# A change to a kernel

A Trainium2 kernel in Tile. Each change is traced through the code before it is run; then its result is given, and at the end why.

## The inputs

From the reference program:

~~~python
D_MODEL = 1024
BATCH = 1
SEQ = 512
DEPTH = 2
CTX_LEN = 256
GRID_W = 64
N_BRANCH = 3
NA_HEADS = 8
NA_DH = 64
NA_KH = 8
NA_KW = 16
MLA_HEADS = 8
MLA_NOPE = 64
MLA_ROPE = 32
MLA_V = 64
MLA_Q_RANK = 384
MLA_KV_RANK = 256
MLA_QBLOCK = 128
LRU_W = 512
LRU_BLOCKS = 8
LRU_BS = LRU_W // LRU_BLOCKS
LRU_C = 8.0
CONV_W = 4
D_FF = 4 * D_MODEL
ROPE_BASE = 10000.0
EPS = 1e-6
NEG = -1e30
NA_WIDTH = NA_HEADS * NA_DH
MLA_WIDTH = MLA_HEADS * MLA_V
MLA_QK = MLA_NOPE + MLA_ROPE
SPLITS = (NA_WIDTH, NA_WIDTH, NA_WIDTH, MLA_Q_RANK, MLA_KV_RANK, MLA_ROPE, LRU_W, LRU_W, N_BRANCH * D_MODEL)
IN_COLS = sum(SPLITS)
kernel_name = "hybrid_na_mla_rglru_prefix_block"
~~~

The reference program's inputs, by name, type and shape:

~~~text
x: float32 [1, 512, 1024]
c: float32 [1, 1024]
ctx: float32 [1, 256, 1024]
c_ctx: float32 [1024]
w_mod: float32 [2, 1024, 6144]
b_mod: float32 [2, 6144]
g_mix: float32 [2, 1024]
g_mlp: float32 [2, 1024]
w_in: float32 [2, 1024, 6304]
na_q_gain: float32 [2, 64]
na_k_gain: float32 [2, 64]
na_rpb: float32 [2, 8, 15, 31]
mla_qa_gain: float32 [2, 384]
w_q_b: float32 [2, 384, 768]
mla_kva_gain: float32 [2, 256]
w_kv_b: float32 [2, 256, 1024]
mla_q_gain: float32 [2, 96]
mla_k_gain: float32 [2, 96]
lru_conv_w: float32 [2, 4, 512]
lru_conv_b: float32 [2, 512]
lru_wa: float32 [2, 2, 8, 64, 64]
lru_ba: float32 [2, 2, 512]
lru_wx: float32 [2, 2, 8, 64, 64]
lru_bx: float32 [2, 2, 512]
lru_lambda: float32 [2, 2, 512]
w_na_o: float32 [2, 512, 1024]
w_mla_o: float32 [2, 512, 1024]
w_lru_o: float32 [2, 512, 1024]
w_o: float32 [2, 1024, 1024]
w_ff1: float32 [2, 1024, 4096]
w_ff2: float32 [2, 4096, 1024]
~~~

## The kernel

This version passes the check below. Parts that the changes do not touch are left out, as marked.

~~~python
import math
from contextlib import ExitStack
import numpy as np
import concourse.bacc as _bacc
import concourse.bass as bass
import concourse.tile as tile
from concourse import mybir
from concourse._compat import with_exitstack
from concourse.bass_utils import run_bass_kernel_spmd
F32 = mybir.dt.float32
F32R = mybir.dt.float32r
BF16 = mybir.dt.bfloat16
I32 = mybir.dt.int32
AF = mybir.ActivationFunctionType
ALU = mybir.AluOpType
AX = mybir.AxisListType.X
D = 1024
LAT = 512
CTX = 256
TOK = LAT + CTX
ROWS = 8
COLS = 64
H = 8
KT = 8
LW = 512
EPS = 1e-6
NEG = -1e30
S_NQ, S_NK, S_NV, S_MQ, S_MKV, S_LU, S_LG, S_G = 0, 512, 1024, 1536, 1920, 2208, 2720, 3232
V_GMIX, V_GMLP, V_BMOD, V_CW, V_CB, V_BA, V_BX, V_LAM = 0, 8, 16, 64, 80, 84, 92, 100
V_QA, V_KVA, V_NAQ, V_NAK, V_MQN, V_MKN = 108, 111, 113, 114, 115, 116
NV = 117
NPG = 46
NRAW = 2
PE_COLS = tuple(range(8, 16))
ROPE_PERM = np.concatenate([np.arange(0, 8), np.arange(16, 24), np.arange(8, 16), np.arange(24, 32)])
def _cut(w, c0, m):
    k = w.shape[0]
    return w[:, c0:c0 + m].reshape(k // 128, 128, m).transpose(1, 0, 2)
# ... lines 39 to 54 left out
        return _cut(a["w_in"][i], key[2], 128)
    if kind == "tok":
        w = _cut(a["w_in"][i], key[2], key[3])[:, key[4]:key[4] + key[5]]
        if key[2] == S_MKV:
            w = np.concatenate([w[:, :, :256], w[:, :, 256:][:, :, ROPE_PERM]], axis=2)
        return w
    if kind == "qb":
        w = a["w_q_b"][i].reshape(384, H, 96)
        w = np.concatenate([w[:, :, :64], w[:, :, 64:][:, :, ROPE_PERM]], axis=2)
        w = w[:, 4 * key[2]:4 * key[2] + 4].reshape(384, 384)
        return _cut(w, 0, 384)[:, key[3]:key[3] + key[4]]
    if kind == "kvb":
        w = a["w_kv_b"][i].reshape(256, H, 128)[:, 4 * key[2]:4 * key[2] + 4]
        w = np.concatenate([w[:, :, :64].reshape(256, 256), w[:, :, 64:].reshape(256, 256)], axis=1)
        return _cut(w, 0, 512)
    if kind == "br":
        w = (a["w_na_o"], a["w_lru_o"], a["w_mla_o"])[key[2]][i]
        return np.concatenate([_cut(w, 256 * key[3], 128), _cut(w, 256 * key[3] + 128, 128)], axis=1)
    if kind == "o":
        return _cut(a["w_o"][i], 128 * key[2], 128)
    if kind == "ff1":
        return _cut(a["w_ff1"][i], 128 * key[2], 128)
    if kind == "ff2":
        return _cut(a["w_ff2"][i][1024 * key[2]:1024 * key[2] + 1024], 128 * key[3], 128)
    if kind == "lru":
        out = np.zeros((128, 2, 2, 2, 128), np.float32)
        for d in range(2):
            for g, w in enumerate((a["lru_wa"], a["lru_wx"])):
                for f in range(2):
                    for b in range(2):
                        out[64 * b:64 * b + 64, d, g, f, 64 * b:64 * b + 64] = w[i, d, 4 * key[2] + 2 * f + b]
        return out.reshape(128, 8, 128)
    raise KeyError(kind)
def _all_keys(depth):
    keys = []
    for i in range(depth):
        for c0, n in ((S_LU, 4), (S_LG, 4), (S_G, 24)):
            keys += [("in", i, c0 + 128 * j) for j in range(n)]
        for half in range(2):
            for base in (S_NK, S_NQ, S_NV):
                keys += [("tok", i, base + 256 * half, 256, 4 * p, 4) for p in range(2)]
            keys += [("qb", i, half, 0, 2), ("qb", i, half, 2, 1), ("kvb", i, half)]
        keys += [("tok", i, S_MQ, 384, 2 * p, 2) for p in range(4)]
        keys += [("tok", i, S_MKV, 288, k0, n) for k0, n in ((0, 3), (3, 3), (6, 2))]
        keys += [("lru", i, f) for f in range(2)]
        keys += [("br", i, b, m) for b in range(3) for m in range(4)]
        keys += [("o", i, m) for m in range(8)]
        keys += [("ff1", i, m) for m in range(32)]
        keys += [("ff2", i, c, m) for c in range(4) for m in range(8)]
    return keys
def _offsets(depth):
    off, at = {}, 0
    for k in _all_keys(depth):
        a, b = _page_shape(k)
        off[k] = at
        at += 128 * a * b
    return off, at
def _na_key_tiles(n):
    return {0: [0, 1], 1: [0, 1, 2], 2: [1, 2, 3], 3: [2, 3]}[n]
def _bias_layout():
    col = {}
    at = 0
    for n in range(4):
        col[n] = at
        at += 128 * len(_na_key_tiles(n))
    return col, at
@with_exitstack
def kernel_body(ctx: ExitStack, tc: tile.TileContext, A: dict, order: list, record: bool, tap=None):
    nc = tc.nc
    ctx.enter_context(tc.manual_schedule())
    depth = A["vec"].shape[0]
    woff, _ = _offsets(depth)
    act, dve, pool, pe = nc.scalar, nc.vector, nc.gpsimd, nc.tensor
    if tap is None:
        tap = lambda *a: None
    LA, LOOK = 4, 1
    MR2 = 2
    WM0 = "AD"
    GM1 = (99, 8)
    GMD = "AD"
    MR0 = 0.2
    GH = (6, 3)
    GR = (0.6, 1)
    YE = 'DDDDDDDD'
    ODE = 'PP'
    DF = (0, 1, 1, 1, 0, 1)
    LRE = 'PPPD'
    MR1 = 0.3
    MR3 = 0.3
    MR4 = 2
    NG0 = (2, 1)
    CM = 2
    SCE = "DPPPPPPP"
    SHE = "PPPPPPPP"
    LOE = "DDDDDDDD"
    C1 = 3
    C2 = 2
    S0 = 3
    TL0 = 6, 12, 5, "DPDPDPDP"
    TL1 = 8, 8, 2, "DDDPDDDP"
    TL4 = 4, 8, 4, "DPDPDPDP"
    TL5 = 8, 10, 2, "DDDDDDDD"
    TL2 = 8, 12, 5, "DPDPDPDP"
    TL3 = 12, 6, 3, "DDDDDDDD"
    SQ0 = None
    SQ1 = None
    ALT = ("AD", "PD")
    WOR = 1
    FFR = 1
    LDR = 1
    WOM = ('PD', 'alt')
    FFM = ('PD', 'alt')
    mark = getattr(tap, "mark", lambda *a: None)
    cst = ctx.enter_context(tc.tile_pool(name="cst", bufs=1))
    sml = ctx.enter_context(tc.tile_pool(name="sml", bufs=2))
    wp = ctx.enter_context(tc.tile_pool(name="wp", bufs=1))
    tp = ctx.enter_context(tc.tile_pool(name="tp", bufs=1))
    psp = ctx.enter_context(tc.tile_pool(name="psp", bufs=1, space=bass.MemoryType.PSUM))
    drp = ctx.enter_context(tc.tile_pool(name="drp", bufs=1, space=bass.MemoryType.DRAM))
    cnt = [0]
    def nm(s):
        cnt[0] += 1
        return f"{s}_{cnt[0]}"
    def pg(name, dt=F32):
        return tp.tile([128, TOK], dt, tag="t", bufs=NPG, name=nm(name))
    def ld(name):
        return tp.tile([128, TOK], F32, tag="ld", bufs=4, name=nm(name))
    def dps(name):
        return psp.tile([128, 1024], F32, tag="D", bufs=2, name=nm(name))
    def aps(name):
        return psp.tile([128, 512], F32, tag="A", bufs=4, name=nm(name))
    def small(name, shape, dt=F32, bufs=2):
        return sml.tile(shape, dt, tag=name, bufs=bufs, name=nm(name))
    class Stream:
        def __init__(self):
            self.nraw = self.nsp = self.nget = 0
            self.mode = "PD"
            self.raw, self.hl, self.low, self.defer = {}, {}, None, True
        def load(self, j):
            while self.nraw <= j and self.nraw < len(order):
                k = order[self.nraw]
                a, b = _page_shape(k)
                t = wp.tile([128, 1024], F32, tag="wr", bufs=NRAW, name=nm("wr"))[:, :a * b]
                nc.sync.dma_start(t, A["wst"][woff[k]:woff[k] + 128 * a * b].rearrange("(p n) -> p n", p=128))
                self.raw[self.nraw] = t
                self.nraw += 1
        def split(self, j):
            while self.nsp <= j and self.nsp < len(order):
                self.load(self.nsp)
                t = self.raw.pop(self.nsp)
                a, b = _page_shape(order[self.nsp])
                hi = wp.tile([128, 1024], F32R, tag="wh", bufs=8, name=nm("wh"))[:, :a * b]
                lo = wp.tile([128, 1024], F32R, tag="wh", bufs=8, name=nm("wl"))[:, :a * b]
                mode = self.mode if self.mode != "alt" else ALT[self.nsp % 2]
                if mode[0] == "A":
                    act.activation(hi, t, AF.Copy)
                else:
                    pool.tensor_scalar(hi, t, 1.0, 0.0, op0=ALU.mult, op1=ALU.add)
                self.flush()
                self.low = (dve if mode[1] == "D" else pool, lo, t, hi)
                if not self.defer:
                    self.flush()
                self.hl[self.nsp] = (hi.rearrange("p (a b) -> p a b", a=a), lo.rearrange("p (a b) -> p a b", a=a))
                self.nsp += 1
        def flush(self):
            if self.low is not None:
                eng, lo, t, hi = self.low
                eng.tensor_tensor(out=lo, in0=t, in1=hi, op=ALU.subtract)
                self.low = None
        def get(self, key):
            if record:
                order.append(key)
            assert order[self.nget] == key, (order[self.nget], key)
            self.split(self.nget)
            if self.nsp == self.nget + 1:
                self.flush()
            self.nget += 1
            return self.hl.pop(self.nget - 1)
        def ahead(self):
            if not record:
                self.split(self.nget + LOOK)
                self.load(self.nget + LOOK + 1)
    W = Stream()
    class Background:
        def __init__(self):
            self.q = []
            self.rate = 1.0
            self.credit = 0.0
        def add(self, g, front=False):
            self.q.insert(0, g) if front else self.q.append(g)
            return g
        def step(self):
            self.credit += self.rate
            while self.credit >= 1:
                self.credit -= 1
                while self.q:
                    if next(self.q[0], self) is self:
                        self.q.pop(0)
                    else:
                        break
        def finish(self, g):
            while g in self.q:
                for _ in self.q[0]:
                    pass
                self.q.pop(0)
            for _ in g:
                pass
    bg = Background()
    ident = cst.tile([128, 128], F32, name="ident")
    ones_f = cst.tile([128, 128], F32, name="ones_f")
    dve.memset(ones_f, 1.0)
    junk = cst.tile([128, TOK], BF16, name="junk")
    junk_a = cst.tile([128, 96], BF16, name="junk_a")
    rope = cst.tile([128, 2, 4, 32], F32, name="rope")
    vec = [cst.tile([128, NV], F32, name=f"vec{i}") for i in range(depth)]
    rep = [cst.tile([128, 64], F32, name=f"rep{i}") for i in range(depth)]
    mods = [cst.tile([128, 2, 48], F32, name=f"mods{i}") for i in range(depth)]
    cT = cst.tile([128, 8, 2], F32, name="cT")
    th_d = [drp.tile([24, 128, TOK], F32, name=f"th_d{i}") for i in range(depth)]
    o_d = [drp.tile([8, 128, TOK], F32, name=f"o_d{i}") for i in range(depth)]
    x_d = drp.tile([8, 128, LAT], F32, name="x_d")
    def spread_c(streams=(0, 1)):
        if not sB:
            sB[:] = [pg("sB") for _ in range(3)]
        for s in streams:
            ps = dps("sB")
            for j in range(KT):
                pe.matmul(ps[:, 128 * j:128 * j + 128], sT[:, j, s:s + 1].to_broadcast([128, 128]), ident, start=True, stop=True)
            act.activation(sB[s], ps[:, :768], AF.Copy)
            act.activation(sB[2][:, 256 * s:256 * s + 256], ps[:, 768:], AF.Copy)
    wscp = []
    def load_sc(n):
        for _ in range(n):
            j = len(wscp)
            c = min(768, 1024 * len(PE_COLS) - 768 * j)
            t = pg("wsc")
            nc.sync.dma_start(t[:, :c], A["wsc"][:, 768 * j:768 * j + c])
            wscp.append(t)
    nc.sync.dma_start(cT, A["cT"])
    nc.sync.dma_start(ident, A["ident"])
    nc.sync.dma_start(vec[0], A["vec"][0])
    x = []
    for k in range(KT):
        t = pg("x")
        nc.sync.dma_start(t, A["x"][k])
        x.append(t)
    del t
    sT = cst.tile([128, 8, 2], F32, name="sT")
# ... lines 303 to 329 left out
    def mods_gen(i):
        for g in range(5 if i == 0 else 0, 16):
            yield from mod_group(i, g, (0, 1) if i < depth - 1 or g < 6 else (0,))
    mbg, cbg = Background(), Background()
    def split_sb(src, hi, lo):
        act.activation(hi, src, AF.Copy)
        dve.tensor_tensor(out=lo, in0=src, in1=hi, op=ALU.subtract)
    def split_ps(ps, hi, lo, scale=None, late=None):
        if scale is None:
            act.activation(hi, ps, AF.Copy)
        else:
            act.activation(hi, ps, AF.Copy, scale=scale)
        def low():
            if scale is None:
                dve.tensor_tensor(out=lo, in0=ps, in1=hi, op=ALU.subtract)
            else:
                dve.scalar_tensor_tensor(out=lo, in0=ps, scalar=scale, in1=hi, op0=ALU.mult, op1=ALU.subtract)
        low() if late is None else late.append(low)
    def rsqrt_steps(y, ss, n, mul):
        v = small("rs_v", [128, 24])[:, :n]
# ... lines 350 to 360 left out
    def rsqrt_small(y, ss, n, mul):
        for _ in rsqrt_steps(y, ss, n, mul):
            pass
    def bc(ap, n):
        return ap.rearrange("p (t o) -> p t o", o=1).to_broadcast([128, ap.shape[1], n])
    def segs(n):
        return ((0, 512), (512, n)) if n > 512 else ((0, n),)
    def mm_T(ps, wh, wl, hi, lo, sg, kts, at=None):
        for k in range(kts):
            for a, b in sg[::-1] if k % 2 else sg:
                c = a if len(sg) > 1 else 0
                for wt, mv in ((wh, hi), (wh, lo), (wl, hi)):
                    pe.matmul(ps[:, c:c + b - a], wt[:, k, :], mv[k][:, a:b], start=k == 0 and wt is wh and mv is hi,
                              stop=k == kts - 1 and wt is wl)
            if k == at:
                W.ahead()
            elif k == 2:
                W.flush()
            tick()
    def tick():
        bg.step()
        cbg.step()
        mbg.step()
    def T_tile(key, hi, lo, sg, name):
        wh, wl = W.get(key)
        ps = dps(name)
        mm_T(ps, wh, wl, hi, lo, sg, KT, at=0)
        return ps
    class Norm:
        def __init__(self, i, xs, gcol, sccol, shcol, groups):
            self.i, self.xs, self.groups, self.shcol = i, xs, groups, shcol
            self.cols = (gcol, sccol)
            self.ss = [None] * len(groups)
            self.H, self.L, self.G, self.R, self.acc = [None] * KT, [None] * KT, {}, {}, {}
        def stat(self, k, g, eng=None):
            a, b = self.range(g)
            n = b - a
            t = pg("sq")
            act.activation(t[:, :n], self.xs[k][:, a:b], AF.Square)
            e = k % 2 if eng is None else 0
            if (e, g) not in self.acc:
                self.acc[e, g] = t
            else:
                acc = self.acc[e, g]
                (eng or (pool, dve)[e]).tensor_tensor(out=acc[:, :n], in0=acc[:, :n], in1=t[:, :n], op=ALU.add)
        def sum(self, g):
            a, b = self.range(g)
            self.ss[g] = aps("ss")
            ne = sum(h == g for _, h in self.acc)
            for t in range((b - a) // 128):
                for e in range(ne):
                    pe.matmul(self.ss[g][:, 2 * t:2 * t + 2], self.acc[e, g][:, 128 * t:128 * t + 128], ones_f[:, 0:2],
                              start=e == 0, stop=e == ne - 1)
        def rstd(self, g):
            a, b = self.range(g)
            n = b - a
            nt = n // 128
            y = small("rstd", [128, 6])[:, :nt]
            rsqrt_small(y, self.ss[g][:, :2 * nt].rearrange("p (t e) -> p t e", e=2)[:, :, 0], nt, 1.0 / D)
            self.R[g] = self.acc[0, g]
            self.acc = {e: t for e, t in self.acc.items() if e[1] != g}
            pool.tensor_tensor(out=self.R[g][:, :n].rearrange("p (t n) -> p t n", n=128),
                               in0=ident.rearrange("p (t n) -> p t n", t=1).to_broadcast([128, nt, 128]),
                               in1=bc(y, 128), op=ALU.mult)
        def spread(self, g):
            a, b = self.range(g)
            n = b - a
            ps = dps("R") if n > 512 else aps("R")
            for c, d_ in segs(n):
                pe.matmul(ps[:, c:d_], ones_f, self.R[g][:, c:d_], start=True, stop=True)
            act.activation(self.R[g][:, :n], ps[:, :n], AF.Copy)
        def gain(self, k0=0, k1=8):
            i = self.i
            for s in sorted({s for sg in self.groups for s, _, _ in sg}):
                if s not in self.G:
                    self.G[s] = small("G", [128, 8], bufs=4)
                dve.scalar_tensor_tensor(out=self.G[s][:, k0:k1], in0=mods[i][:, s, self.cols[1] + k0:self.cols[1] + k1], scalar=1.0,
                                         in1=vec[i][:, self.cols[0] + k0:self.cols[0] + k1], op0=ALU.add, op1=ALU.mult)
        def range(self, g):
            return self.groups[g][0][1], self.groups[g][-1][2]
        def scale_x(self, k, g, eng=dve):
            a, b = self.range(g)
            t = pg("xn")
            eng.tensor_tensor(out=t[:, :b - a], in0=self.xs[k][:, a:b], in1=self.R[g][:, :b - a], op=ALU.mult)
            return t
        def shift(self, k, g, t):
            i = self.i
            a, b = self.range(g)
            for s, c, d_ in self.groups[g]:
                pool.tensor_scalar(t[:, c - a:d_ - a], t[:, c - a:d_ - a], self.G[s][:, k:k + 1],
                                   mods[i][:, s, self.shcol + k:self.shcol + k + 1], op0=ALU.mult, op1=ALU.add)
            if self.H[k] is None:
                self.H[k], self.L[k] = pg("h", F32R), pg("l", F32R)
        def split(self, k, g, t):
            a, b = self.range(g)
            split_sb(t[:, :b - a], self.H[k][:, a:b], self.L[k][:, a:b])
        def finish(self, g, wait, gap, engines):
# ... lines 458 to 465 left out
            for k in range(KT):
                t = self.scale_x(k, g, pool if engines[k] == "P" else dve)
                self.shift(k, g, t)
                for _ in range(gap):
# ... lines 470 to 500 left out
    def norm_tail(nr, g, w0, wait, gap, engines):
        for _ in range(w0):
            yield
        nr.sum(g)
        yield from nr.finish(g, wait, gap, engines)
    bias_col, bias_w = _bias_layout()
    class Softmax:
        def __init__(self, S, sg, P, bias):
            self.S, self.sg, self.P, self.bias = S, sg, P, bias
            self.l2, self.nmx = small("l2", [128, 2], bufs=6), small("nmx", [128, 1], bufs=6)
        def maxima(self):
            if self.bias is not None:
                (c0, w0), (c1, w1) = self.sg
                m2 = small("m2", [128, 2], bufs=6)
                dve.tensor_tensor_reduce(out=self.P[:, :w0], in0=self.S[:, c0:c0 + w0], in1=self.bias, scale=1.0, scalar=-3.0e38,
                                         op0=ALU.add, op1=ALU.max, accum_out=m2[:, 0:1])
                dve.reduce_max(m2[:, 1:2], self.S[:, c1:c1 + w1], axis=AX)
                dve.tensor_scalar(self.nmx, m2[:, 0:1], m2[:, 1:2], -1.0, op0=ALU.max, op1=ALU.mult)
            else:
                (c0, w), = self.sg
                dve.reduce_max(self.nmx, self.S[:, c0:c0 + w], axis=AX, negate=True)
        def exp(self):
            if self.bias is not None:
                (c0, w0), (c1, w1) = self.sg
                act.activation(self.P[:, :w0], self.P[:, :w0], AF.Exp, bias=self.nmx, accum_out=self.l2[:, 0:1])
                act.activation(self.P[:, w0:w0 + w1], self.S[:, c1:c1 + w1], AF.Exp, bias=self.nmx, accum_out=self.l2[:, 1:2])
            else:
                (c0, w), = self.sg
                act.activation(self.P[:, :w], self.S[:, c0:c0 + w], AF.Exp, bias=self.nmx, accum_out=self.l2[:, 0:1])
        def scale(self):
            w = sum(n for _, n in self.sg)
            if self.bias is not None:
                dve.tensor_tensor(out=self.l2[:, 0:1], in0=self.l2[:, 0:1], in1=self.l2[:, 1:2], op=ALU.add)
            rl = small("rl", [128, 1], bufs=6)
            dve.reciprocal(rl, self.l2[:, 0:1])
            pool.tensor_scalar(self.P[:, :w], self.P[:, :w], rl, 1.0, op0=ALU.mult, op1=ALU.mult)
    def attn_groups(kind, h, need_ctx):
        out = []
        for pair in ((0, 1), (2, 3)):
            if kind == "na":
                win = [_na_key_tiles(n) for n in pair]
                com = [t for t in win[0] if t in win[1]]
                ext = [t for w in win for t in w if t not in com]
                out.append((h, pair, win, com + [4, 5] + ext, True))
            else:
                out.append((h, pair, [[0, 1, 2, 3]] * 2, [0, 1, 2, 3, 4, 5], False))
        if need_ctx:
            out.append((h, (4, 5), [[], []], [4, 5], False))
        return out
    def v_evac(Vs, t, ps):
        b = 4 * t
        while b < 4 * t + 4:
            e = min(4 * t + 4, (b // 6 + 1) * 6)
            dst = Vs[b // 6][:, 128 * (b % 6):128 * (b % 6) + 128 * (e - b)].rearrange("p (r q d) -> p r q d", q=4, d=64)
            src = ps[:, 64 * (b - 4 * t):64 * (e - 4 * t)].rearrange("p (r q d) -> p r q d", q=2, d=64)
            if e == 4 * t + 4 and b == 4 * t:
                split_ps(src, dst[:, :, 0:4:3, :], dst[:, :, 1:3, :])
            else:
                dve.tensor_copy(dst[:, :, 0:4:3, :], src)
                dve.tensor_tensor(out=dst[:, :, 1:3, :], in0=src, in1=dst[:, :, 0:4:3, :], op=ALU.subtract)
            b = e
    def v_block(Vs, t, h):
        b = 4 * t + h % 4
        return Vs[b // 6][:, 128 * (b % 6):128 * (b % 6) + 128]
    class Pipe:
        def __init__(self, LA, getqk, getv, getbias, geto, fill):
            self.LA, self.getqk, self.getv, self.getbias, self.geto, self.fill = LA, getqk, getv, getbias, geto, fill
            self.pend, self.pv, self.vq, self.soft, self.late = [], {}, [], None, []
        def feed(self, groups):
            for g in groups:
                st = {"g": g}
                for e in range(2):
                    u = (st, e)
                    sm = self.s_step(u)
                    sm.maxima()
                    self.scale()
                    self.fill()
                    self.pop(len(self.pend) >= self.LA, sm)
                    self.pend.append(u)
        def scale(self):
            if self.soft is not None:
                self.soft.scale()
                self.soft = None
        def pop(self, take=True, sm=None):
# ... lines 585 to 594 left out
            if u is not None:
                while self.vq:
                    self.v_step(self.vq.pop(0))
                if u[1] == 1:
                    self.vq.append(u[0])
        def drain(self):
            self.scale()
            while self.pend or self.vq:
# ... lines 603 to 610 left out
                if u is not None and u[1] == 1:
                    self.vq.append(u[0])
        def flush(self):
            for f in self.late:
                f()
            self.late = []
        def s_step(self, u):
# ... lines 618 to 623 left out
            S = dps("S")
            rngs = [(0, 128 * win[e][0], w)] if w else []
            rngs.append((512, 512, 256))
            if not w:
                sg = [(512, 256)]
# ... lines 629 to 635 left out
            P = pg("P")
# ... lines 637 to 643 left out
        def t_step(self, u):
            st, e = u
            h, pair, win, union, biased = st["g"]
            P = st.pop(("P", e))
# ... lines 648 to 653 left out
            for p_ in range(len(st["hi"])):
# ... lines 655 to 657 left out
                T = aps("T")
# ... lines 659 to 665 left out
        def v_step(self, st):
            h, pair, win, union, biased = st["g"]
            V = self.getv(h)
# ... lines 669 to 675 left out
            for j, t in enumerate(union):
                who = [e for e in range(2) if t in win[e] + [4, 5]]
                a, b = 128 * who[0], 128 * (who[-1] + 1)
                for part in ("hi", "lo"):
                    ops.append((t, st[part][j // 3][:, j % 3, a:b], c0 + a, c0 + b))
            for i_, (t, mv, a, b) in enumerate(ops):
                pe.matmul(o[:, a:b], v_block(V, t, h), mv, start=i_ == 0, stop=i_ == len(ops) - 1, skip_group_check=True)
# ... lines 683 to 697 left out
    def load_sh(g, js):
        for j in js:
            shp[g, j] = pg("wsh")
            nc.sync.dma_start(shp[g, j], A["wmod"][0, g, j])
    nrm = Norm(0, x, V_GMIX, 8, 0, (((0, 0, 512), (1, 512, 768)),))
    shacc = cst.tile([128, 2, 8, 2], F32, name="shacc")
    def load_cols(k):
        last_c = len(PE_COLS) - 1 if k == KT - 1 else k
        load_sc((8 * last_c + 13) // 6 - len(wscp))
        if k not in PE_COLS:
            load_sh(k // 3, (3, k % 3) if k % 3 == 0 else (k % 3,))
    def pe_col(c):
        ps = aps("scp")
        for j in range(KT):
            n = 8 * c + j
            pe.matmul(ps[:, 0:2], wscp[n // 6][:, 128 * (n % 6):128 * (n % 6) + 128], sT[:, j, :], start=j == 0, stop=j == KT - 1)
        return ps
    def col_add(c, ps):
        k = PE_COLS[c]
        dve.tensor_tensor(out=mods[0][:, :, k], in0=ps[:, 0:2], in1=vec[0][:, V_BMOD + k:V_BMOD + k + 1].to_broadcast([128, 2]),
                          op=ALU.add)
    def shift_col(k):
        t, tail = shp.pop((k // 3, k % 3)), shp[k // 3, 3]
        for s in range(2):
            dve.scalar_tensor_tensor(out=junk, in0=t, scalar=1.0, in1=sB[s], op0=ALU.mult, op1=ALU.mult,
                                     accum_out=shacc[:, s, k, 0:1])
            dve.scalar_tensor_tensor(out=junk[:, 0:256], in0=tail[:, 256 * (k % 3):256 * (k % 3) + 256], scalar=1.0,
                                     in1=sB[2][:, 256 * s:256 * s + 256], op0=ALU.mult, op1=ALU.mult,
                                     accum_out=shacc[:, s, k, 1:2])
        m = mods[0][:, :, k]
        dve.tensor_tensor(out=m, in0=shacc[:, :, k, 0], in1=shacc[:, :, k, 1], op=ALU.add)
        dve.tensor_tensor(out=m, in0=m, in1=vec[0][:, V_BMOD + k:V_BMOD + 1 + k].to_broadcast([128, 2]), op=ALU.add)
    pec = {}
    def cols_pe(k):
        pec[k] = [(c, pe_col(c)) for c, col in enumerate(PE_COLS) if col in (k, 8 + k)]
    def cols_dve(k):
        if k not in PE_COLS:
            shift_col(k)
        for c, ps in pec.pop(k):
            col_add(c, ps)
        nrm.gain(k, k + 1)
    def first_k(k):
        for (wh, wl), ps in zip(fw, pss):
            for c, (a, b) in list(enumerate(((0, 512), (512, 768))))[::-1 if k % 2 else 1]:
                for wt, mv in ((wh, nrm.H), (wh, nrm.L), (wl, nrm.H)):
                    o = ps[c][:, :b - a] if isinstance(ps, tuple) else ps[:, a:b]
                    pe.matmul(o, wt[:, k, :], mv[k][:, a:b], start=k == 0 and wt is wh and mv is nrm.H,
                              stop=k == KT - 1 and wt is wl)
    def scale_k(k):
        eng = pool if SCE[k] == "P" else dve
        eng.tensor_tensor(out=x[k], in0=x[k], in1=nrm.R[0], op=ALU.mult)
    def finish_k(k):
        t = x[k]
        if SHE[k] == "P":
            nrm.shift(k, 0, t)
        else:
            for s, a, b in nrm.groups[0]:
                act.activation(t[:, a:b], t[:, a:b], AF.Identity, bias=mods[0][:, s, k:k + 1], scale=nrm.G[s][:, k:k + 1])
            nrm.H[k], nrm.L[k] = pg("h", F32R), pg("l", F32R)
        act.activation(nrm.H[k], t, AF.Copy)
        (pool if LOE[k] == "P" else dve).tensor_tensor(out=nrm.L[k], in0=t, in1=nrm.H[k], op=ALU.subtract)
    first = [("in", 0, S_LG + 128 * j) for j in range(3)]
    W.mode = WM0
# ... lines 761 to 782 left out
    nrm.spread(0)
    fw.append(W.get(first[1]))
    for k in range(CM, C1):
        cols_pe(k)
    for k in range(S0):
        scale_k(k)
    for k in range(1, C2):
        cols_dve(k)
    fw.append(W.get(first[2]))
    W.mode = "PD"
    for k in range(6, KT):
# ... lines 794 to 817 left out
    for i in range(depth):
        last = i == depth - 1
        vc = vec[i]
        nq = LAT if last else TOK
        qt = nq // 128
        sgq, sga = segs(nq), segs(TOK)
        hi, lo = nrm.H, nrm.L
        x = None
# ... lines 826 to 851 left out
            dve.reciprocal(z_, z_)
            dve.tensor_tensor(out=z_, in0=z_, in1=e_, op=ALU.mult)
            dve.tensor_tensor(out=w_, in0=z_, in1=z_, op=ALU.mult)
            dve.tensor_scalar(sp, w_, 2.0 / 17.0, 2.0 / 15.0, op0=ALU.mult, op1=ALU.add)
            for d_ in (13, 11, 9, 7, 5, 3, 1):
                dve.tensor_tensor(out=sp, in0=sp, in1=w_, op=ALU.mult)
                dve.tensor_scalar(sp, sp, 2.0 / d_, None, op0=ALU.add)
                if d_ % 4 == 1:
                    yield
            dve.tensor_tensor(out=sp, in0=sp, in1=z_, op=ALU.mult)
            dve.scalar_tensor_tensor(out=sp, in0=nl, scalar=0.0, in1=sp, op0=ALU.max, op1=ALU.add)
            dve.tensor_scalar(sp4, sp, 4.0, None, op0=ALU.mult)
            dve.tensor_scalar(spm8, sp, -8.0, None, op0=ALU.mult)
        mark(f"L{i} lu/lg")
        u, uh, ul, gl, hs = [None] * 4, [None] * 4, [None] * 4, [None] * 4, [None] * 4
        def lu_tile(f):
            ps = T_tile(("in", i, S_LU + 128 * f), hi, lo, sga, "lu")
            lu = pg("lu")
            act.activation(lu[:, :512].rearrange("p (r c) -> p r c", r=ROWS),
                           ps[:, :512].rearrange("p (c r) -> p r c", r=ROWS), AF.Copy)
            act.activation(lu[:, 512:TOK], ps[:, 512:TOK], AF.Copy)
            def conv():
                t = pg("u")
                cw = lambda j: vc[:, V_CW + 4 * j + f:V_CW + 4 * j + f + 1]
                dve.tensor_scalar(t, lu, cw(2), vc[:, V_CB + f:V_CB + f + 1], op0=ALU.mult, op1=ALU.add)
                for a, b in ((0, 512), (512, 768)):
                    for j in (0, 1, 3):
                        d_ = j - 2
                        o0, o1 = max(a, a - d_), min(b, b - d_)
                        dve.scalar_tensor_tensor(out=t[:, o0:o1], in0=lu[:, o0 + d_:o1 + d_], scalar=cw(j),
                                                 in1=t[:, o0:o1], op0=ALU.mult, op1=ALU.add)
                    yield
                u[f], uh[f], ul[f] = t, pg("uh", F32R), pg("ul", F32R)
                split_sb(t, uh[f], ul[f])
                yield
            bg.add(conv(), front=f == 3)
        def lg_out(f, ps):
            gl[f] = pg("gl")
            if isinstance(ps, tuple):
                for (a, b), p_ in zip(sgq, ps):
                    act.activation(gl[f][:, a:b], p_[:, :b - a], AF.Gelu_apprx_tanh)
            else:
                act.activation(gl[f][:, :nq], ps[:, :nq], AF.Gelu_apprx_tanh)
        def lg_tile(f):
            lg_out(f, T_tile(("in", i, S_LG + 128 * f), hi, lo, sgq, "lg"))
        def lru_gen(fp):
            fs = (2 * fp, 2 * fp + 1)
            both = [(d_, f) for d_ in range(2) for f in fs]
            wh, wl = W.get(("lru", i, fp))
            W.ahead()
            r_, g_, s_ = {}, {}, {}
            for d_, f in both:
                for g, lst, bcol in ((0, r_, V_BA), (1, g_, V_BX)):
                    ps = [aps("lr"), aps("lr")]
                    w0 = 4 * d_ + 2 * g + f % 2
                    for (a, b), p_ in zip(sga, ps):
                        for wt, mv in ((wh, uh), (wh, ul), (wl, uh)):
                            pe.matmul(p_[:, :b - a], wt[:, w0, :], mv[f][:, a:b], start=wt is wh and mv is uh, stop=wt is wl)
                    t = pg("rg")
                    for (a, b), p_ in zip(sga, ps):
                        act.activation(t[:, a:b], p_[:, :b - a], AF.Sigmoid,
                                       bias=vc[:, bcol + 4 * d_ + f:bcol + 4 * d_ + f + 1])
                    lst[d_, f] = t
                    yield
            for d_, f in both:
                t = pg("hh")
                act.activation(t, r_[d_, f], AF.Tanh, scale=sp4[:, 4 * d_ + f:4 * d_ + f + 1])
                s_[d_, f] = t
                (pool if LRE[i] == "P" else dve).tensor_tensor(out=g_[d_, f], in0=g_[d_, f], in1=u[f], op=ALU.mult)
                yield
            for d_, f in both:
                act.activation(r_[d_, f], r_[d_, f], AF.Exp, scale=spm8[:, 4 * d_ + f:4 * d_ + f + 1])
                yield
            for d_, f in both:
                act.activation(s_[d_, f], s_[d_, f], AF.Sqrt)
            for d_, f in both:
                s, r, g = s_[d_, f], r_[d_, f], g_[d_, f]
                dve.scalar_tensor_tensor(out=s, in0=r, scalar=1.0, in1=s, op0=ALU.add, op1=ALU.mult)
                dve.tensor_tensor(out=g, in0=g, in1=s, op=ALU.mult)
                yield
                if d_ == 0:
                    dve.tensor_tensor_scan(s[:, 512:768], r[:, 512:768], g[:, 512:768], 0.0, ALU.mult, ALU.add)
                    dve.tensor_tensor_scan(s[:, 0:512], r[:, 0:512], g[:, 0:512], s[:, 767:768], ALU.mult, ALU.add)
                    hs[f] = s
                else:
                    dve.tensor_tensor_scan(s[:, ::-1], r[:, ::-1], g[:, ::-1], 0.0, ALU.mult, ALU.add)
                    (pool if LRE[2 + i] == "P" else dve).tensor_tensor(out=s[:, :nq], in0=hs[f][:, :nq], in1=s[:, :nq], op=ALU.add)
                    hs[f] = None
                    yield
                    o = gl[f]
                    dve.tensor_tensor(out=o[:, :512].rearrange("p (c r) -> p c r", r=ROWS),
                                      in0=o[:, :512].rearrange("p (c r) -> p c r", r=ROWS),
                                      in1=s[:, :512].rearrange("p (r c) -> p c r", r=ROWS), op=ALU.mult)
                    if nq > 512:
                        dve.tensor_tensor(out=o[:, 512:], in0=o[:, 512:], in1=s[:, 512:], op=ALU.mult)
                    if ODE[i] == "A":
                        yield
                        act.dma_start(o_d[i][f][:, :nq], o[:, :nq])
                    else:
                        pool.dma_start(o_d[i][f][:, :nq], o[:, :nq])
                    u[f] = uh[f] = ul[f] = gl[f] = None
                yield
        gate_no = [0]
        gq = 8 * len(sgq)
        def gate_gen():
            while gate_no[0] < 24:
                g = gate_no[0]
                gate_no[0] += 1
                wh, wl = W.get(("in", i, S_G + 128 * g))
                t = pg("th")
                for a, b in sgq:
                    ps = aps("gt")
                    for k in range(KT):
                        for wt, mv in ((wh, hi), (wh, lo), (wl, hi)):
                            pe.matmul(ps[:, :b - a], wt[:, k, :], mv[k][:, a:b], start=k == 0 and wt is wh and mv is hi,
                                      stop=k == KT - 1 and wt is wl)
                        if k == 0 and (a, b) == sgq[0]:
                            W.ahead()
                        elif k == 2:
                            W.flush()
                        if k == KT - 1:
                            act.activation(t[:, a:b], ps[:, :b - a], AF.Tanh, scale=0.5)
                            if (a, b) == sgq[-1]:
                                act.dma_start(th_d[i][g][:, :nq], t[:, :nq])
                        yield
        ggen = gate_gen()
        gdone = [0]
        def gate_step(n=1):
            for _ in range(n):
                if gdone[0] < 24 * gq:
                    next(ggen)
                    gdone[0] += 1
        def gate_align():
            while gdone[0] % 8:
                gate_step()
        def gate_tile():
            n = gq - gdone[0] % gq
            for _ in range(n):
                gate_step()
                tick()
        W.defer = DF[0]
        bg.rate = 0.5 if i == 0 else 1
        mbg.rate = MR0 if i == 0 else 0
        if i == 0:
            mgen = mbg.add(mods_gen(0))
        bg.q = [g for g in bg.q if g is pend_fin]
        bg.add(small_gen())
        if i == 0:
            for f in range(3):
                lg_out(f, first_ps[f])
            first_ps = None
        else:
            for f in range(3):
                lg_tile(f)
        bg.rate = 0.5
        if pend_fin is not None:
            bg.finish(pend_fin)
        lu_tile(0)
        lu_tile(1)
        lg_tile(3)
        bg.rate = 0.8 if last else 0.6
        lu_tile(2)
        l0 = bg.add(lru_gen(0))
        lu_tile(3)
        mark(f"L{i} lru gates")
        for j in range(7 if not last else 10):
            if j == GM1[i]:
                W.mode = GMD
            gate_tile()
            if j == 1:
                l1 = bg.add(lru_gen(1))
        mbg.rate = MR1 if i == 0 else 0
        NA_UNITS = 8 * (4 if last else 6)
        GAFTER = 4
        ustate = [0]
        def na_fill():
            ustate[0] += 1
            want = (24 - GAFTER) * gq
            left = max(want - gdone[0], 0)
            rem = max(NA_UNITS + 3 - ustate[0], 1)
            gate_step((left + rem - 1) // rem)
            bg.step()
            if MR3:
                mbg.step()
        o_na = [None] * 4
        na = {}
        def qk_norm(pgs, toks):
# ... lines 1039 to 1042 left out
            for p in range(len(pgs)):
                n = min(3, toks - 3 * p) * 256
                sqs.append((pg("sqs"), n))
                pool.tensor_tensor(out=sqs[p][0][:, :n], in0=pgs[p][:, :n], in1=pgs[p][:, :n], op=ALU.mult)
                yield
            for p, (sq, n) in enumerate(sqs):
# ... lines 1049 to 1074 left out
        def na_prep(pr):
            qk = na["qk", pr // 2]
            res = []
            for nme, toks in (("q", qt), ("k", 6)):
                a, b = pg(nme + "Th", F32R), pg(nme + "Tl", F32R)
                for c0, c1 in segs(128 * toks):
                    T = aps("qkT")
# ... lines 1082 to 1089 left out
        def bias_of(h, pair):
            if (h, pair) not in btile:
                btile.clear()
                t = ld("bias")
                a = bias_col[pair[0]]
                nc.sync.dma_start(t[:, :640], A["bias"][i, h, :, a:a + 640])
                btile[h, pair] = t
            return btile[h, pair]
        def na_o(h):
            if o_na[h // 2] is None:
                o_na[h // 2] = pg("o_na")
            return o_na[h // 2]
        def na_qk(h):
            a, b, c, d_ = na["T", h // 2]
            e = h % 2
            return a, b, c, d_, 64 * e, 64 * e + 64
        pipe = Pipe(LA, na_qk, lambda h: na["V", h // 4], bias_of, na_o, na_fill)
        for pr in range(4):
            if pr % 2 == 0:
# ... lines 1109 to 1146 left out
        gate_align()
        W.mode = "PP"
        bg.rate = 1
        dg = bg.add(pipe.drain(), front=True)
# ... lines 1151 to 1164 left out
        for f in range(4):
            pool.dma_start(o_d[i][4 + f][:, :nq], o_na[f][:, :nq])
        o_na = None
        rsqrt_small(rm[:, 0:6], ssm[:, 0:6], 6, 1.0 / 384)
# ... lines 1169 to 1175 left out
        KR = small("KR", [128, 6, 32], bufs=1)
# ... lines 1177 to 1203 left out
        def m_T(dst, view, kts, toks, gcol):
            for k in range(kts):
                T = dps("mT")
                for t in range(toks):
                    pe.transpose(T[:, 128 * t:128 * t + 128], view[t // 2][:, t % 2, 128 * k:128 * k + 128], ident)
                a, b = pg("mTh", F32R), pg("mTl", F32R)
                split_ps(T[:, :128 * toks], a[:, :128 * toks], b[:, :128 * toks], vc[:, gcol + k:gcol + k + 1])
                dst[0].append(a)
                dst[1].append(b)
                yield
        bg.rate = 4.0 / gq
# ... lines 1215 to 1225 left out
        def mla_proj(half):
# ... lines 1227 to 1234 left out
            def squares(pgs, sums, w, n):
                for j in range(n):
                    act.activation(junk_a[:, :w], pgs[j // 8][:, 96 * (j % 8):96 * (j % 8) + w], AF.Square, accum_out=sums[:, j:j + 1])
                    if j % 2:
                        yield
# ... lines 1240 to 1260 left out
            def chain():
                eng = pool if half else dve
                yield from rsqrt_steps(r, ss, 24, 1.0 / 96)
                yield
# ... lines 1265 to 1300 left out
        def mla_prep(h):
            res = ml["T", h] = [0, 96]
            for nme, toks in (("q", qt), ("k", 6)):
                pgs = ml[nme, h // 4]
                a, b = pg(nme + "Th", F32R), pg(nme + "Tl", F32R)
                for c0, c1 in segs(128 * toks):
                    T = aps("qkT")
# ... lines 1308 to 1316 left out
        gate_tile()
        chs.append(mla_proj(1))
        mqT = mkT = None
        bg.add(mla_prep(0))
# ... lines 1321 to 1324 left out
        def branch_src(b):
            oh, ol = [], []
            for f in range(4):
                if b < 2:
                    t = pg("or")
                    nc.sync.dma_start(t[:, :nq], o_d[i][4 - 4 * b + f][:, :nq])
                else:
                    t = o_mla[f]
                a, c = pg("oh", F32R), pg("ol", F32R)
                split_sb(t[:, :nq], a[:, :nq], c[:, :nq])
                oh.append(a)
                ol.append(c)
                if f % 2:
                    yield
# ... lines 1339 to 1343 left out
        def mla_o(h):
            if o_mla[h // 2] is None:
                o_mla[h // 2] = pg("o_mla")
            return o_mla[h // 2]
        def mla_fill():
            bg.step()
            mbg.step()
        pipe = Pipe(LA, lambda h: ml["T", h], lambda h: ml["V", h // 4], None, mla_o, mla_fill)
        mbg.rate = MR2
        mbg.add(chs[1])
# ... lines 1354 to 1373 left out
        def th_load(s):
            if s < 24 and s not in th:
                b, g0, m = steps[s]
                th[s] = ld("thr")
                nc.sync.dma_start(th[s][:, :nq], th_d[i][g0 + m][:, :nq])
        wcur = [None]
        def branch_tile(s):
# ... lines 1381 to 1391 left out
            if b == 0:
                y[m] = pg("y")
                dve.scalar_tensor_tensor(out=y[m][:, :nq], in0=t[:, :nq], scalar=1.0, in1=ps[:, :nq],
                                         op0=ALU.add, op1=ALU.mult)
                return
            dve.scalar_tensor_tensor(out=t[:, :nq], in0=t[:, :nq], scalar=1.0, in1=ps[:, :nq], op0=ALU.add, op1=ALU.mult)
            if b == 1:
                pool.tensor_tensor(out=y[m][:, :nq], in0=y[m][:, :nq], in1=t[:, :nq], op=ALU.add)
            else:
                (pool if YE[m] == "P" else dve).tensor_tensor(out=y[m][:, :nq], in0=y[m][:, :nq], in1=t[:, :nq], op=ALU.add)
                yh[m], yl[m] = pg("yh", F32R), pg("yl", F32R)
                split_sb(y[m][:, :nq], yh[m][:, :nq], yl[m][:, :nq])
                y[m] = None
        bg.rate = 1
# ... lines 1406 to 1419 left out
        for s in range(8, 16):
            branch_tile(s)
            t = pg("x")
            k = s - 8
            nc.sync.dma_start(t[:, :nq], A["x"][k][:, :nq] if i == 0 else x_d[k])
            x.append(t)
        bg.finish(s1)
        for s in range(16, 24):
# ... lines 1428 to 1457 left out
        LEAD = 5
        bg.rate = LDR
        nxt = None if last else Norm(i + 1, x, V_GMIX, 8, 0, two)
        for c in range(4):
            uh, ul, ut = [None] * 8, [None] * 8, [None] * 8
            def ff1(m, sg):
                ps = T_tile(("ff1", i, 8 * c + m), h2, l2_, sg, "f1")
                a, b = sg[0][0], sg[-1][1]
                if uh[m] is None:
                    uh[m], ul[m] = pg("uh", F32R), pg("ul", F32R)
                t = pg("rl")
                p0 = a if len(sg) > 1 else 0
                act.activation(t[:, a:b], ps[:, p0:p0 + b - a], AF.Relu)
                pool.tensor_tensor(out=t[:, a:b], in0=t[:, a:b], in1=t[:, a:b], op=ALU.mult)
                split_sb(t[:, a:b], uh[m][:, a:b], ul[m][:, a:b])
            m0 = 0
# ... lines 1474 to 1500 left out
            for g, parts in enumerate(two):
# ... lines 1502 to 1504 left out
                for m in range(8):
# ... lines 1506 to 1509 left out
                    if g == 0:
                        pool.dma_start(x_d[m], x[m][:, :LAT])
                    nxt.stat(m, g, SQ1 if g else None)
                if g == 0:
# ... lines 1514 to 1519 left out
def _host(a):
# ... lines 1521 to 1543 left out
    for i in range(depth):
        def put(c, v):
            v = np.asarray(v).reshape(-1, 128).T
            vec[i, :, c:c + v.shape[1]] = v
        put(V_GMIX, a["g_mix"][i])
        put(V_GMLP, a["g_mlp"][i])
        put(V_BMOD, a["b_mod"][i])
        put(V_CW, a["lru_conv_w"][i])
        put(V_CB, a["lru_conv_b"][i])
        put(V_BA, a["lru_ba"][i])
        put(V_BX, a["lru_bx"][i])
        put(V_LAM, a["lru_lambda"][i])
        put(V_QA, a["mla_qa_gain"][i])
        put(V_KVA, a["mla_kva_gain"][i])
        put(V_NAQ, np.concatenate([a["na_q_gain"][i]] * 2))
        put(V_NAK, np.concatenate([a["na_k_gain"][i]] * 2))
        put(V_MQN, np.concatenate([a["mla_q_gain"][i][:64], np.ones(64, f)]))
        put(V_MKN, np.concatenate([a["mla_k_gain"][i][:64], np.ones(64, f)]))
        rep[i, :, :32] = a["mla_q_gain"][i][64:][ROPE_PERM]
        rep[i, :, 32:] = a["mla_k_gain"][i][64:][ROPE_PERM]
# ... lines 1564 to 1592 left out
def _declare(nc, host):
    aps = {k: nc.dram_tensor(k, v.shape, F32, kind="ExternalInput").ap() for k, v in host.items()}
    aps["out"] = nc.dram_tensor("out_0_dram", (KT, 128, LAT), F32, kind="ExternalOutput").ap()
    return aps
def build(nc, host, tap=None):
    order = []
    try:
        tmp = _bacc.Bacc("TRN2", target_bir_lowering=False, num_devices=1)
        aps = _declare(tmp, host)
        with tile.TileContext(tmp) as tc:
            kernel_body(tc, aps, order, True)
            raise _Recorded()
    except _Recorded:
        pass
    aps = _declare(nc, host)
    with tile.TileContext(nc) as tc:
        kernel_body(tc, aps, order, False, tap)
def kernel(**inputs):
    a = {k: np.asarray(v) for k, v in inputs.items()}
    host = _host(a)
    nc = _bacc.Bacc("TRN2", target_bir_lowering=False, num_devices=1)
    build(nc, host)
    r = run_bass_kernel_spmd(nc, [host], core_ids=[0])
    o = np.asarray(r.results[0]["out_0_dram"]).reshape(D, LAT).T
    o = o.reshape(COLS, ROWS, D).transpose(1, 0, 2).reshape(1, LAT, D)
    return np.ascontiguousarray(o)
~~~

## The check

Each version is built for the chip and then run in the instruction-level simulator with its race detector on. The run must end, and the outputs must be finite and agree with the reference within bounds. A version can fail by a data race, a semaphore race, a deadlock, NaN or inf, wrong values, a read of memory that it has not written, or a refusal by the build. The simulator fills memory that was never written with NaN and refuses most reads of bytes that still belong to an earlier tile. Tile gives a tile its slot at its first write; tiles of one tag take their slots in the order in which the code first writes them, while other ready work may be reordered; a deadlock over slots is found when the kernel is built. The race detector takes semaphore waits and drains, with what follows from them, as order. Queue order serves between TensorE's matmuls and transposes, except in the row-tile case below; on another engine it does not order a compute instruction's write after an earlier compute instruction's read, whatever the distance. It also counts as data races, when nothing orders them, two engines on one PSUM bank and 32-partition quadrant, reads included; two matmuls from different row tiles of one tiling mode into one bank and quadrant; and two Pool instructions in which different Q7 cores both read or both write the same 16 partitions, the cores being counted from each operand's start partition. A wait on an engine's compute instruction covers its earlier compute instructions. Most reads of SBUF or PSUM bytes last written under another tensor's name are refused, padding included.

## Change 1, to the kernel above

~~~diff
--- before.py
+++ after.py
@@ -127,7 +127,7 @@
     act, dve, pool, pe = nc.scalar, nc.vector, nc.gpsimd, nc.tensor
     if tap is None:
         tap = lambda *a: None
-    LA, LOOK = 4, 1
+    LA, LOOK = 4, 2
     MR2 = 2
     WM0 = "AD"
     GM1 = (99, 8)
~~~

### Trace

1. There is one hunk: `LA, LOOK = 4, 1` becomes `LA, LOOK = 4, 2`. `LOOK` is used only in `ahead()`: `self.split(self.nget + LOOK)` and `self.load(self.nget + LOOK + 1)`. It touches tags "wr" (`NRAW` = 2) and "wh" (`bufs=8`). No shape, DRAM offset or PSUM tile changes directly.

2. Tag "wr". Do two raw slots suffice? `split` loads page n, pops it and issues its hi, and its lo at once unless `defer` is set; `load` then runs exactly one page past the split ones, as before. Raw pages alive stay at one waiting plus one being split. The deferred `low` is flushed when the next page is split, so its raw slot frees in program order. This closes.

3. Tag "wh", a plain tile. Each page takes hi and lo, so 8 slots hold 4 pages. In `mm_T`, `ahead()` runs at k = 0 with page C in use and nget = C+1. Formerly pages C to C+2 were split, 3 pairs. Now C to C+3 are, 4 pairs, 8 slots. The slots needed by C+3 come from C-1, whose matmuls all precede in program order. A lone tile closes, with no slack.

4. Is a page ever held across another `get`? Yes: `lru_gen` does `wh, wl = W.get(("lru", i, fp))` then `W.ahead()`, and keeps wh, wl over eight yields of matmuls. It runs from `bg.step()` inside `tick()`, inside another tile's k loop. Call its page L; the host tile's page is L-1. With LOOK 1, L-1 to L+2 is 4 pairs, exactly 8 slots. With LOOK 2, L-1 to L+3 is 5 pairs, 10 slots. The fifth pair must wait for reads that come later in the program.

5. Does that wait alone close a cycle? Assuming the layer 0 mode "PD", hi is on Pool and lo on DVE. L+3 waits for page L-1, whose remaining matmuls need inputs already written and a PSUM tile already held. PE can finish them, so this first overflow drains.

6. When does `lru_gen(0)` start? In layer 0, `lu_tile(2)` adds conv(2), then l0 is queued behind it. At rate 0.6, `lu_tile(3)` has 8 ticks, between 4 and 5 steps. If `small_gen` (partly left out; four yields printed) has ended in the roughly 16 earlier steps shared with two convs, conv(2) takes three steps and l0 starts at the fourth, near k = 5. One or two of its eight matmul groups are then issued.

7. Next, `bg.add(conv(), front=f == 3)` puts conv(3) ahead of l0, and the first gate tile gets L+1. At its k = 0, `W.ahead()` splits up to L+4. Live pages are L (six or seven groups to come), L+1, L+2, L+3, L+4: 10 slots again. Pool's hi(L+4) waits for L or L+1 to be released; the gate's k = 2 `W.flush()` puts lo(L+4) on DVE, blocked likewise.

8. What follows on DVE and ScalarE? conv(3) needs three steps, about five ticks, so its later DVE multiplies and `split_sb(t, uh[f], ul[f])` are issued after k = 2. DVE holds them behind lo(L+4). ScalarE's `act.activation(hi, src, AF.Copy)` for uh[3] waits for DVE, and `tc.manual_schedule()` without `engines=` makes every engine issue its instructions in the order written, so later ScalarE work waits too.

9. Can PE still release L or L+1? Tag "A" has 4 slots. Gate segment 0 holds one, and its Tanh is now behind the blocked copy. The next lru group takes two, and gate segment 1 takes the fourth. The following lru group needs two more, freed only by Sigmoid or Tanh on ScalarE. PE stops with matmuls left on both L and L+1: gate segment 1 has most of its k still to go.

10. The cycle: PE waits for ScalarE, ScalarE for DVE, DVE and Pool for a "wh" slot, the slot for PE. Were l0 to start later, conv(3) would precede it and step 5's drain would apply to layer 0. Layer 1 sets `GMD = "AD"` at j = 8, and there an overflow would block ScalarE directly. Other multi-page users (`proj_tok`, `mla_proj`) are left out.

11. Data order: the extra splits write fresh tiles tracked by slot, and `hl` is popped by index against the recorded order, so no wrong page is read. The forecast rests on the shortage: five pairs against four, closing a slot cycle in the first layer's LRU and gate overlap. Deadlock is expected at build time; the only reservation is the hidden length of `small_gen`.

Verdict before the run: it deadlocks (chance of passing: 8 in 100).

### Result

The version deadlocked.

~~~text
DeadlockException: Deadlock detected!
Tile wh_162_1062 (needed by I-1064, InstTensorScalarPtr from kernel.py::212) is waiting for a slot of tag 'wh' of pool 'wp' (bufs=8); all of that tag's slots are held by wh_128_818, wh_137_894, wh_144_960, wh_150_1010, wl_129_819, wl_138_895, wl_145_961, wl_151_1011.
Tile wr_196_1218 (needed by I-1219, InstDMACopy from kernel.py::198) is waiting for a slot of tag 'wr' of pool 'wp' (bufs=2); all of that tag's slots are held by wr_152_1014, wr_164_1066.
Tile lr_175_1119 (needed by I-1123, InstMatmult from kernel.py::909) is waiting for a slot of tag 'A' of pool 'psp' (bufs=4); all of that tag's slots are held by gt_161_1058, lr_171_1100, lr_172_1101, lr_174_1118.
If the tiles on a line above must be live at the same time, raise bufs= for their tag or give some of them another tag.
  line 1614, in kernel: build(nc, host)
  line 1608, in build: with tile.TileContext(nc) as tc:
~~~

## Trying a fix

Steps 4 and 7 to 10 found this. `wh_162_1062` is the fifth pair's hi behind four held pairs; `gt_161_1058` and three lr tiles fill tag 'A', so `lr_175_1119` waits. `wr_196_1218` waits for a raw slot behind those splits. The lookahead must count the page `lru_gen` holds.

~~~diff
--- before.py
+++ after.py
@@ -190,4 +190,5 @@
             self.nraw = self.nsp = self.nget = 0
             self.mode = "PD"
+            self.held = False
             self.raw, self.hl, self.low, self.defer = {}, {}, None, True
         def load(self, j):
@@ -231,8 +232,10 @@
             self.nget += 1
             return self.hl.pop(self.nget - 1)
-        def ahead(self):
+        def ahead(self, look=1):
             if not record:
-                self.split(self.nget + LOOK)
-                self.load(self.nget + LOOK + 1)
+                if self.held:
+                    look = 1
+                self.split(self.nget + look)
+                self.load(self.nget + look + 1)
     W = Stream()
     class Background:
@@ -374,5 +377,5 @@
                               stop=k == kts - 1 and wt is wl)
             if k == at:
-                W.ahead()
+                W.ahead(LOOK)
             elif k == 2:
                 W.flush()
@@ -899,4 +902,5 @@
             both = [(d_, f) for d_ in range(2) for f in fs]
             wh, wl = W.get(("lru", i, fp))
+            W.held = True
             W.ahead()
             r_, g_, s_ = {}, {}, {}
@@ -914,4 +918,5 @@
                     lst[d_, f] = t
                     yield
+            W.held = False
             for d_, f in both:
                 t = pg("hh")
@@ -967,5 +972,5 @@
                                       stop=k == KT - 1 and wt is wl)
                         if k == 0 and (a, b) == sgq[0]:
-                            W.ahead()
+                            W.ahead(LOOK)
                         elif k == 2:
                             W.flush()
~~~

With the LRU page held, host and held page plus two split pages make four pairs, eight slots; otherwise `mm_T` and the gates use one page plus three, again eight. Left-out `ahead()` callers, which may hold several pages, keep their old depth of 1. No SBUF is added. The remaining risk is a left-out place that calls `mm_T` or steps a gate while another page is held, which would show as a second slot deadlock. Chance of passing: 77 in 100.

The patched version passed the check.

The run confirms that the slot cycle is gone, though the version was not run on a chip. It does not show which of the six edits suffices. The patch cures the fault for the check by limiting live pages. It gives up part of the change: `look` is 1 while `lru_gen` holds its page, and any left-out caller of `ahead()` keeps 1. That such callers may hold several pages was a guess at left-out lines.

## Why change 1 failed

The rule is the code's: `bufs=8` on tag "wh" and two tiles a page let four pages be live, and a write to a fifth must wait for reads. That wait closes a cycle when those reads come later in the program and need what queues behind the write. Before the change, `LOOK` at 1 kept the gate's `W.ahead()` at L+3, four pages with `lru_gen`'s L.

On a chip. The build stops while the instructions are being ordered, so no program exists and nothing reaches a chip.

The trace in hindsight. The forecast was right. Step 7 decided it, with five live pages against four pairs. Step 9 is false in "gate segment 1 takes the fourth" and "needs two more": the fourth "A" slot is lr_174 of the second lru group issued after the gate began, and that group lacks one tile, lr_175. By the printed rates, gate segment 1 had not begun, so its "most of its k still to go" is also off. Step 6 rested on the partly hidden `small_gen`; the deadlock settles that doubt for the verdict. Steps 7 and 8 are false about k = 2: `W.defer = DF[0]` sets 0, so `split` issues lo(L+4) at once, at k = 0, and conv(3)'s DVE work comes after it, not only the later part. The DVE and ScalarE links of step 8 remain likely, not printed. The patched version bears out the count: it passed with depth 2 kept in `mm_T` and the gates wherever no LRU page is held.

To carry over. When a prefetch depth is raised, count the live tiles of its tag at every place where a generator keeps a fetched page across yields while its host fetches others, and follow which in-order queues the blocked write then stops.
